# Filler matmuls on the tensor engine between the dependent steps of the last attention head

A Trainium2 kernel in raw Bass, reviewed for correctness before it was run.

## The reference

~~~python
import math
import jax, jax.numpy as jnp
from jax import lax
import numpy as np
D_MODEL = 1024
BATCH = 1
SEQ = 512
DEPTH = 2
DEC_BATCH = 8
DEC_SEQ = 1
PAST_LEN = 512
PAGE_SIZE = 128
M_HEADS = 4
M_HEAD_DIM = 128
G_HEADS = 4
G_KEY_DIM = 64
G_VAL_DIM = 128
G_GATE_RANK = 16
G_GATE_TAU = 16.0
A_HEADS = 8
A_QK_DIM = 64
A_V_DIM = 128
CHUNK = 64
Q_BLOCK = 128
FFN_HIDDEN = 2816
CONV_WIDTH = 3
NORM_EPS = 1e-6
N_REC_LAYERS = (DEPTH + 1) // 2
N_ATT_LAYERS = DEPTH // 2
M_W = M_HEADS * M_HEAD_DIM
GK_W = G_HEADS * G_KEY_DIM
GV_W = G_HEADS * G_VAL_DIM
REC_IN_SIZES = (M_W, M_W, M_W, M_W, M_HEADS, M_HEADS, GK_W, GK_W, GV_W, GV_W, G_GATE_RANK)
REC_IN_W = sum(REC_IN_SIZES)
REC_OUT_W = M_W + GV_W
A_QK_W = A_HEADS * 2 * A_QK_DIM
A_V_W = A_HEADS * A_V_DIM
ATT_IN_W = 2 * A_QK_W + A_V_W
kernel_name = 'hybrid_mlstm_gla_diffattn_convffn_step'
def rms_norm(x, gain):
    xf = x.astype(jnp.float32)
    y = xf * lax.rsqrt(jnp.mean(xf * xf, axis=-1, keepdims=True) + NORM_EPS)
    return (y * gain.astype(jnp.float32)).astype(x.dtype)
def _to_chunks(a, L):
    B, T, H = a.shape[:3]
    a = a.reshape((B, T // L, L, H) + a.shape[3:])
    return jnp.moveaxis(a, (1, 3), (0, 2))
def _from_chunks(a):
    a = jnp.moveaxis(a, (0, 2), (1, 3))
    return a.reshape((a.shape[0], a.shape[1] * a.shape[2]) + a.shape[3:])
def mlstm_chunkwise(q, k, v, i_pre, f_pre, c0, n0, m0):
    f32 = jnp.float32
    T = q.shape[1]
    L = CHUNK if T % CHUNK == 0 else T
    mask = jnp.tril(jnp.ones((L, L), dtype=bool))
    xs = (_to_chunks(q.astype(f32), L), _to_chunks(k.astype(f32), L), _to_chunks(v.astype(f32), L),
          _to_chunks(i_pre.astype(f32), L), _to_chunks(jax.nn.log_sigmoid(f_pre.astype(f32)), L))
    def step(carry, chunk):
        c, n, m = carry
        qc, kc, vc, ic, lfc = chunk
        b = jnp.cumsum(lfc, axis=-1)
        inter = b + m[..., None]
        intra = jnp.where(mask, b[..., :, None] - b[..., None, :] + ic[..., None, :], -jnp.inf)
        m_t = jnp.maximum(inter, jnp.max(intra, axis=-1))
        w_inter = jnp.exp(inter - m_t)
        s = jnp.einsum('bhtd,bhsd->bhts', qc, kc) * jnp.exp(intra - m_t[..., None])
        num = w_inter[..., None] * jnp.einsum('bhvk,bhtk->bhtv', c, qc) + jnp.einsum('bhts,bhsv->bhtv', s, vc)
        den = w_inter * jnp.einsum('bhk,bhtk->bht', n, qc) + jnp.sum(s, axis=-1)
        h = num / jnp.maximum(jnp.abs(den), jnp.exp(-m_t))[..., None]
        m_new = m_t[..., -1]
        w_end = jnp.exp(b[..., -1:] - b + ic - m_new[..., None])
        decay = jnp.exp(b[..., -1] + m - m_new)
        c_new = decay[..., None, None] * c + jnp.einsum('bhs,bhsv,bhsk->bhvk', w_end, vc, kc)
        n_new = decay[..., None] * n + jnp.einsum('bhs,bhsk->bhk', w_end, kc)
        return (c_new, n_new, m_new), h
    (c, n, m), hs = lax.scan(step, (c0.astype(f32), n0.astype(f32), m0.astype(f32)), xs)
    return _from_chunks(hs), c, n, m
def gla_chunked(q, k, v, log_a, s0):
    f32 = jnp.float32
    T = q.shape[1]
    L = CHUNK if T % CHUNK == 0 else T
    mask = jnp.tril(jnp.ones((L, L), dtype=bool))[:, :, None]
    xs = (_to_chunks(q.astype(f32), L), _to_chunks(k.astype(f32), L), _to_chunks(v.astype(f32), L),
          _to_chunks(log_a.astype(f32), L))
    def step(s, chunk):
        qc, kc, vc, lac = chunk
        bc = jnp.cumsum(lac, axis=2)
        o_inter = jnp.einsum('bhtk,bhkv->bhtv', qc * jnp.exp(bc), s)
        decay = jnp.exp(jnp.where(mask, bc[:, :, :, None, :] - bc[:, :, None, :, :], -jnp.inf))
        a = jnp.einsum('bhtk,bhsk,bhtsk->bhts', qc, kc, decay)
        o = o_inter + jnp.einsum('bhts,bhsv->bhtv', a, vc)
        b_end = bc[:, :, -1]
        s_new = jnp.exp(b_end)[..., None] * s + jnp.einsum('bhsk,bhsv->bhkv', kc * jnp.exp(b_end[:, :, None, :] - bc), vc)
        return s_new, o
    s, os_ = lax.scan(step, s0.astype(f32), xs)
    return _from_chunks(os_), s
def rec_mixer(h, w_in, b_mgate, w_gate_up, b_gate, m_norm_g, g_norm_g, w_out, c0, n0, m0, s0):
    B, T, _ = h.shape
    f32 = jnp.float32
    idx = np.cumsum(REC_IN_SIZES)[:-1].tolist()
    mq, mk, mv, mo, mi, mf, gq, gk, gv, gg, glr = jnp.split(h @ w_in, idx, axis=-1)
    heads = lambda a, nh: a.reshape(B, T, nh, -1)
    mi = mi + b_mgate[:M_HEADS]
    mf = mf + b_mgate[M_HEADS:]
    hm, c, n, m = mlstm_chunkwise(heads(mq, M_HEADS), heads(mk, M_HEADS) * M_HEAD_DIM ** -0.5,
                                  heads(mv, M_HEADS), mi, mf, c0, n0, m0)
    hm = rms_norm(hm, m_norm_g) * jax.nn.sigmoid(heads(mo, M_HEADS).astype(f32))
    log_a = jax.nn.log_sigmoid((glr @ w_gate_up + b_gate).astype(f32)) / G_GATE_TAU
    hg, s = gla_chunked(heads(gq, G_HEADS) * G_KEY_DIM ** -0.5, heads(gk, G_HEADS), heads(gv, G_HEADS),
                        heads(log_a, G_HEADS), s0)
    hg = rms_norm(hg, g_norm_g) * jax.nn.silu(heads(gg, G_HEADS).astype(f32))
    mix = jnp.concatenate([hm.reshape(B, T, M_W), hg.reshape(B, T, GV_W)], axis=-1).astype(h.dtype)
    return mix @ w_out, c, n, m, s
def att_project(h, w_in, q_g, k_g):
    B, T, _ = h.shape
    q, k, v = jnp.split(h @ w_in, [A_QK_W, 2 * A_QK_W], axis=-1)
    q = rms_norm(q.reshape(B, T, A_HEADS, 2, A_QK_DIM), q_g)
    k = rms_norm(k.reshape(B, T, A_HEADS, 2, A_QK_DIM), k_g)
    return q, k, v.reshape(B, T, A_HEADS, A_V_DIM)
def diff_attend(q, k, v, q_pos, k_pos, lam):
    s = jnp.einsum('bqhcd,bkhcd->bchqk', q, k).astype(jnp.float32) * A_QK_DIM ** -0.5
    s = jnp.where(q_pos[:, None] >= k_pos[None, :], s, -jnp.inf)
    p = jax.nn.softmax(s, axis=-1)
    a = p[:, 0] - lam * p[:, 1]
    return jnp.einsum('bhqk,bkhv->bqhv', a, v.astype(jnp.float32))
def prompt_diff_attention(q, k, v, lam):
    B, T = q.shape[:2]
    qb_len = Q_BLOCK if T % Q_BLOCK == 0 else T
    nb = T // qb_len
    qb = jnp.moveaxis(q.reshape((B, nb, qb_len) + q.shape[2:]), 1, 0)
    pos = jnp.arange(T).reshape(nb, qb_len)
    k_pos = jnp.arange(T)
    out = lax.map(lambda a: diff_attend(a[0], k, v, a[1], k_pos, lam), (qb, pos))
    return jnp.moveaxis(out, 0, 1).reshape(B, T, A_HEADS, A_V_DIM)
def att_output(a, lam_init, out_g, w_out):
    B, T = a.shape[:2]
    o = rms_norm(a, out_g) * (1.0 - lam_init)
    return o.reshape(B, T, A_V_W).astype(w_out.dtype) @ w_out
def conv_ffn(h, w_up, w_gate, conv_w, conv_b, w_down, buf):
    T = h.shape[1]
    u = h @ w_up
    g = h @ w_gate
    up = jnp.concatenate([buf.astype(u.dtype), u], axis=1)
    c = conv_b
    for j in range(CONV_WIDTH):
        c = c + conv_w[j] * up[:, j:j + T]
    y = (jax.nn.gelu(c) * g) @ w_down
    return y, up[:, -(CONV_WIDTH - 1):]
def setup_inputs(seed: int = 0) -> dict:
    key = jax.random.key(seed)
    keys = iter(jax.random.split(key, 48))
    def nrm(shape, scale):
        return jax.random.normal(next(keys), shape, jnp.float32) * scale
    def gain(shape):
        return 1.0 + nrm(shape, 0.02)
    n_pages = PAST_LEN // PAGE_SIZE
    n_pool = (DEC_BATCH * n_pages * 5) // 4
    page_table = jax.random.permutation(next(keys), n_pool)[: DEC_BATCH * n_pages]
    page_table = page_table.reshape(DEC_BATCH, n_pages).astype(jnp.int32)
    f_bias = jnp.linspace(3.0, 6.0, M_HEADS, dtype=jnp.float32)
    return {
        'x_prompt': nrm((BATCH, SEQ, D_MODEL), 1.0),
        'x_sample': nrm((DEC_BATCH, DEC_SEQ, D_MODEL), 1.0),
        'state_mlstm_C': nrm((N_REC_LAYERS, DEC_BATCH, M_HEADS, M_HEAD_DIM, M_HEAD_DIM), 1.0),
        'state_mlstm_n': nrm((N_REC_LAYERS, DEC_BATCH, M_HEADS, M_HEAD_DIM), 1.0),
        'state_mlstm_m': nrm((N_REC_LAYERS, DEC_BATCH, M_HEADS), 1.0),
        'state_gla_S': nrm((N_REC_LAYERS, DEC_BATCH, G_HEADS, G_KEY_DIM, G_VAL_DIM), 0.5),
        'state_ffn_conv': nrm((DEPTH, DEC_BATCH, CONV_WIDTH - 1, FFN_HIDDEN), 1.0),
        'cache_k': nrm((N_ATT_LAYERS, n_pool, PAGE_SIZE, A_HEADS, 2 * A_QK_DIM), 1.0),
        'cache_v': nrm((N_ATT_LAYERS, n_pool, PAGE_SIZE, A_HEADS, A_V_DIM), 1.0),
        'page_table': page_table,
        'norm_mix_g': gain((DEPTH, D_MODEL)),
        'norm_ffn_g': gain((DEPTH, D_MODEL)),
        'rec_w_in': nrm((N_REC_LAYERS, D_MODEL, REC_IN_W), D_MODEL ** -0.5),
        'rec_b_mgate': jnp.concatenate([nrm((N_REC_LAYERS, M_HEADS), 0.1),
                                        f_bias + nrm((N_REC_LAYERS, M_HEADS), 0.1)], axis=-1),
        'rec_w_gate_up': nrm((N_REC_LAYERS, G_GATE_RANK, GK_W), G_GATE_RANK ** -0.5),
        'rec_b_gate': nrm((N_REC_LAYERS, GK_W), 0.1),
        'rec_m_norm_g': gain((N_REC_LAYERS, M_HEAD_DIM)),
        'rec_g_norm_g': gain((N_REC_LAYERS, G_VAL_DIM)),
        'rec_w_out': nrm((N_REC_LAYERS, REC_OUT_W, D_MODEL), REC_OUT_W ** -0.5),
        'att_w_in': nrm((N_ATT_LAYERS, D_MODEL, ATT_IN_W), D_MODEL ** -0.5),
        'att_q_norm_g': gain((N_ATT_LAYERS, A_QK_DIM)),
        'att_k_norm_g': gain((N_ATT_LAYERS, A_QK_DIM)),
        'att_lambda_q1': nrm((N_ATT_LAYERS, A_QK_DIM), 0.1),
        'att_lambda_k1': nrm((N_ATT_LAYERS, A_QK_DIM), 0.1),
        'att_lambda_q2': nrm((N_ATT_LAYERS, A_QK_DIM), 0.1),
        'att_lambda_k2': nrm((N_ATT_LAYERS, A_QK_DIM), 0.1),
        'att_out_norm_g': gain((N_ATT_LAYERS, A_V_DIM)),
        'att_w_out': nrm((N_ATT_LAYERS, A_V_W, D_MODEL), A_V_W ** -0.5),
        'ffn_w_up': nrm((DEPTH, D_MODEL, FFN_HIDDEN), D_MODEL ** -0.5),
        'ffn_w_gate': nrm((DEPTH, D_MODEL, FFN_HIDDEN), D_MODEL ** -0.5),
        'ffn_conv_w': nrm((DEPTH, CONV_WIDTH, FFN_HIDDEN), CONV_WIDTH ** -0.5),
        'ffn_conv_b': nrm((DEPTH, FFN_HIDDEN), 0.02),
        'ffn_w_down': nrm((DEPTH, FFN_HIDDEN, D_MODEL), FFN_HIDDEN ** -0.5),
    }
def reference(x_prompt, x_sample, state_mlstm_C, state_mlstm_n, state_mlstm_m, state_gla_S, state_ffn_conv,
              cache_k, cache_v, page_table, norm_mix_g, norm_ffn_g, rec_w_in, rec_b_mgate, rec_w_gate_up,
              rec_b_gate, rec_m_norm_g, rec_g_norm_g, rec_w_out, att_w_in, att_q_norm_g, att_k_norm_g,
              att_lambda_q1, att_lambda_k1, att_lambda_q2, att_lambda_k2, att_out_norm_g, att_w_out,
              ffn_w_up, ffn_w_gate, ffn_conv_w, ffn_conv_b, ffn_w_down):
    f32 = jnp.float32
    yp, ys = x_prompt, x_sample
    bp_, db_ = x_prompt.shape[0], x_sample.shape[0]
    t_new = x_sample.shape[1]
    n_pages = page_table.shape[1]
    past = n_pages * PAGE_SIZE
    c_p, c_s, n_p, n_s, m_p, m_s, s_p, s_s = [], [], [], [], [], [], [], []
    k_p, k_s, v_p, v_s, f_p, f_s = [], [], [], [], [], []
    for layer in range(DEPTH):
        j = layer // 2
        hp = rms_norm(yp, norm_mix_g[layer])
        hs = rms_norm(ys, norm_mix_g[layer])
        if layer % 2 == 0:
            w = (rec_w_in[j], rec_b_mgate[j], rec_w_gate_up[j], rec_b_gate[j],
                 rec_m_norm_g[j], rec_g_norm_g[j], rec_w_out[j])
            op, c, n, m, s = rec_mixer(hp, *w,
                                       jnp.zeros((bp_, M_HEADS, M_HEAD_DIM, M_HEAD_DIM), f32),
                                       jnp.zeros((bp_, M_HEADS, M_HEAD_DIM), f32),
                                       jnp.zeros((bp_, M_HEADS), f32),
                                       jnp.zeros((bp_, G_HEADS, G_KEY_DIM, G_VAL_DIM), f32))
            c_p.append(c); n_p.append(n); m_p.append(m); s_p.append(s)
            os_, c, n, m, s = rec_mixer(hs, *w, state_mlstm_C[j], state_mlstm_n[j], state_mlstm_m[j], state_gla_S[j])
            c_s.append(c); n_s.append(n); m_s.append(m); s_s.append(s)
        else:
            lam_init = 0.8 - 0.6 * math.exp(-0.3 * layer)
            lam = (jnp.exp(jnp.sum(att_lambda_q1[j].astype(f32) * att_lambda_k1[j].astype(f32)))
                   - jnp.exp(jnp.sum(att_lambda_q2[j].astype(f32) * att_lambda_k2[j].astype(f32))) + lam_init)
            qp, kp, vp = att_project(hp, att_w_in[j], att_q_norm_g[j], att_k_norm_g[j])
            ap = prompt_diff_attention(qp, kp, vp, lam)
            qs, ks, vs = att_project(hs, att_w_in[j], att_q_norm_g[j], att_k_norm_g[j])
            past_k = cache_k[j, page_table].reshape(db_, past, A_HEADS, 2, A_QK_DIM).astype(ks.dtype)
            past_v = cache_v[j, page_table].reshape(db_, past, A_HEADS, A_V_DIM).astype(vs.dtype)
            kk = jnp.concatenate([past_k, ks], axis=1)
            vv = jnp.concatenate([past_v, vs], axis=1)
            as_ = diff_attend(qs, kk, vv, past + jnp.arange(t_new), jnp.arange(past + t_new), lam)
            op = att_output(ap, lam_init, att_out_norm_g[j], att_w_out[j])
            os_ = att_output(as_, lam_init, att_out_norm_g[j], att_w_out[j])
            k_p.append(kp.reshape(kp.shape[:3] + (2 * A_QK_DIM,))); v_p.append(vp)
            k_s.append(ks.reshape(ks.shape[:3] + (2 * A_QK_DIM,))); v_s.append(vs)
        yp = yp + op.astype(yp.dtype)
        ys = ys + os_.astype(ys.dtype)
        fw = (ffn_w_up[layer], ffn_w_gate[layer], ffn_conv_w[layer], ffn_conv_b[layer], ffn_w_down[layer])
        fp, bufp = conv_ffn(rms_norm(yp, norm_ffn_g[layer]), *fw,
                            jnp.zeros((bp_, CONV_WIDTH - 1, FFN_HIDDEN), yp.dtype))
        fs, bufs = conv_ffn(rms_norm(ys, norm_ffn_g[layer]), *fw, state_ffn_conv[layer])
        f_p.append(bufp); f_s.append(bufs)
        yp = yp + fp.astype(yp.dtype)
        ys = ys + fs.astype(ys.dtype)
    return (yp, ys,
            jnp.stack(c_p), jnp.stack(c_s), jnp.stack(n_p), jnp.stack(n_s), jnp.stack(m_p), jnp.stack(m_s),
            jnp.stack(s_p), jnp.stack(s_s),
            jnp.stack(k_p), jnp.stack(k_s), jnp.stack(v_p), jnp.stack(v_s),
            jnp.stack(f_p), jnp.stack(f_s))
_drawn_inputs = setup_inputs
def setup_inputs(seed=0):
    import zlib
    import numpy as np
    out = dict(_drawn_inputs(seed))
    spreads = {}
    factors = {'rec_m_norm_g': 5.813,
     'rec_g_norm_g': 5.55,
     'att_q_norm_g': 6.846,
     'att_k_norm_g': 3.492,
     'att_lambda_k2': 4.949,
     'att_out_norm_g': 6.357,
     'ffn_conv_b': 3.654}
    for name, (base, spread) in spreads.items():
        noise = np.random.default_rng([zlib.crc32(name.encode()), seed]).standard_normal(out[name].shape)
        drawn = base * np.exp(spread * noise) if base else spread * noise
        out[name] = __import__('jax').numpy.asarray(drawn.astype(out[name].dtype))
    for name, factor in factors.items():
        out[name] = (out[name] * factor).astype(out[name].dtype)
    return out
~~~

## The kernel before

This version passed the check below.

Parts that the change does not touch are left out, as marked.

~~~python
import math
from contextlib import ExitStack
import concourse.bass as bass
import numpy as np
from concourse import mybir
P = 128
D_MODEL, T, B = 1024, 512, 8
NT = T + B
HALF = NT // 2
KT = D_MODEL // P
M_HEADS, G_PAIRS, A_HEADS, A_QK = 4, 2, 8, 64
G_KEY = 64
FFN = 2816
FT = FFN // P
KD = FT // 2
PAGE, PAGES, POOL = 128, 4, 40
EPS = 1e-6
LC_M = 128
NC_M = T // LC_M
LC_G = 128
NC_G = T // LC_G
BLK, WIDE = 32, 64
FAR, NEAR = (64, 32), (16, 8, 4, 2)
LEVELS = FAR + NEAR
LAM_INIT = 0.8 - 0.6 * math.exp(-0.3)
NEG = -1e30
S_REC_IN = 29
S_OUT = 8
S_FFN = 2 * FT
S_DOWN = 16
RAW = 4
PHASES = [("rec_in", S_REC_IN, KT), ("rec_out", S_OUT, KT), ("ffn0", S_FFN, KT), ("down0", S_DOWN, KD),
          ("att_q", A_HEADS, KT), ("att_kv", 2 * A_HEADS, KT), ("att_out", S_OUT, KT), ("ffn1", S_FFN, KT), ("down1", S_DOWN, KD)]
FIRST_SLABS = [28, 0, 4, 8, 12]
HEAD_SLABS = [[13, 1, 5, 9, 24, 25], [14, 2, 6, 10, 26, 27], [15, 3, 7, 11, 16, 17], [18, 19, 20, 21, 22, 23]]
REC_TILES = FIRST_SLABS + sum(HEAD_SLABS, [])
PER_HEAD = len(HEAD_SLABS[0])
FIRST = {}
# ... lines 39 to 42 left out
N_SLABS = _n
PARAMS = [("g_mix0", KT), ("g_ffn0", KT), ("g_mix1", KT), ("g_ffn1", KT),
# ... lines 45 to 48 left out
CONSTS = [("ident", P), ("ones", P)]
CONSTS_REC = [("causal_T", P), ("ones_lo", P), ("ones_hi", P), ("near", (len(NEAR) + 2) * WIDE),
              ("reset_m", T), ("w_gate_up", G_PAIRS * P)]
CONSTS_ATT = [("causal", P), ("ones_half", P)]
# ... lines 53 to 66 left out
def build(nc, a):
    F32, F32R, I32 = mybir.dt.float32, mybir.dt.float32r, mybir.dt.int32
    ALU, ACT, AX = mybir.AluOpType, mybir.ActivationFunctionType, mybir.AxisListType
    V, S, G, TE = nc.vector, nc.scalar, nc.gpsimd, nc.tensor
    ds = bass.ds
    ctx = ExitStack()
    with ctx:
        END = 229344
# ... lines 75 to 81 left out
        def sem(name):
            return ctx.enter_context(nc.semaphore(name))
# ... lines 84 to 228 left out
        ps = ctx.enter_context(nc.psum_tensor("ps", [P, 8, 512], F32))
# ... lines 230 to 232 left out
        LATE_BANK = (0, 4, 2, 6, 0, 2, 4, 6)
# ... lines 234 to 244 left out
        IDENT, ONES = c_("ident"), c_("ones")
        F_OUT = FIRST["rec_out"]
# ... lines 247 to 345 left out
                else:
                    with sp.Fori(first, end) as i:
                        for s in range(4):
                            load_slab(name, nk, i, s)
            for n in range(2):
                sp.dma_start(x[:, 4 * n:4 * n + 4, :], a["x"][:, 4 * n:4 * n + 4, :]).then_inc(x_in[n], 16)
            sp.dma_start(cst[:, :], a["cst"]).then_inc(par_in, 16)
            sp.dma_start(par[:, :], a["par"]).then_inc(par_in, 16)
            load_phase("rec_in", (0, 1))
            sp.dma_start(crec[:, :], a["crec"]).then_inc(crec_in, 16)
            load_phase("rec_in", (1, 7))
            load_slab("rec_in", KT, 7, 0)
            load_phase("rec_out", (0, 1))
            load_phase("rec_out", (1, 2))
            load_phase("ffn0", (0, S_FFN // 4))
            load_phase("down0", (0, S_DOWN // 4))
            load_phase("att_q", (0, 1))
            sp.wait_ge(slab_done, FIRST["att_q"])
            sp.dma_start(ptab[:, :], a["page_table"]).then_inc(ptab_in, 16)
            sp.wait_ge(ptab_in, 16)
            def load_page(cache, buf, landed_, b, j, free=None):
                page = sp.value_load(ptab[0:1, ds(PAGES * b + j, 1)], min_val=0, max_val=POOL - 1)
                if free is not None:
                    wait(sp, *free)
                sp.dma_start(buf[:, j, :], a[cache][page]).then_inc(landed_[j], 16)
            load_phase("att_q", (1, 2))
            load_phase("att_kv", (0, 1))
            sp.wait_ge(slab_done, FIRST["att_kv"])
            for j in range(PAGES):
                load_page("cache_k", k_pages, k_in, 0, j)
            for j in range(PAGES):
                load_page("cache_v", v_pages, v_in, 0, j)
            load_phase("att_kv", (1, 2))
            def store_past(b, steps, r):
                wait(sp, steps, "orow", r)
                sp.dma_start(a["past"][b], o_row).then_inc(past_out, 16)
            def load_past(b0, b1):
                sp.wait_ge(past_out, 16 * b1)
                own = a["past"].rearrange("b (q p) n -> (b q) (p n)", p=32)[4 * b0:4 * b1, 0:2 * (4 * P + P)]
                own = own.rearrange("m (i y) -> m i y", i=2)[:, :, 0:4 * P].rearrange("m i (c n) -> m i c n", c=2)
                for i in range(2):
                    for c in range(2):
                        sp.dma_start(o_rows[16 * b0 + 2 * i + c:16 * b1:4, :], own[:, i, c, 0:P]).then_inc(past_in, 16)
            def sample_pages(h, slabs_):
                for j in range(PAGES):
                    load_page("cache_k", k_pages, k_in, h + 1, j, (oneD, f"mul{j}") if isinstance(h, int) else (aD, f"mul{j}", h))
                for s in range(2):
                    slabs_(s)
                for j in range(PAGES):
                    load_page("cache_v", v_pages, v_in, h + 1, j, (aP, "pv", h))
                store_past(h, aA, h)
            sample_pages(0, lambda u: load_slab("att_kv", KT, 0, 8 + u))
            with sp.Fori(0, (A_HEADS - 2) // 2) as i:
                for w in range(2):
                    sample_pages(2 * i + (1 + w), lambda u: load_slab("att_kv", KT, i, 10 + 2 * w + u))
            wait(sp, zD, "mul3")
            load_past(0, B - 1)
            store_past(B - 1, zA, 0)
            load_past(B - 1, B)
            load_slab("att_kv", KT, 0, 22)
            load_slab("att_kv", KT, 0, 23)
            load_phase("ffn1", (0, S_FFN // 4))
            load_phase("down1", (0, S_DOWN // 4))
        @block.tensor
        def _(pe):
            def multiply(name, hi, lo, i, s, bank, k_at, ks, first, last, ready=None, w_at=0, signal=True, free=None):
                f = FIRST[name]
                buf = (f + s) % 2
                pe.wait_ge(lo_split, 4 * i + (f + s + 1))
                if is_a_wait(4 * i + (f + s - 3)):
                    pe.wait_ge(drained, 4 * i + (f + s - 3))
                for k in range(ks):
                    if ready is not None:
                        pe.wait_ge(*ready(w_at + k))
                    w = slice((w_at + k) * P, (w_at + k + 1) * P)
                    for h in range(2):
                        for w_part, m_part in ((w_hi, hi), (w_hi, lo), (w_lo, hi)):
                            start = first and k == 0 and w_part is w_hi and m_part is hi
                            stop = last and k == ks - 1 and w_part is w_lo
                            ins = TE.matmul(half(bank, h), w_part[:, buf, w],
                                            m_part[:, k_at + k, h * HALF:(h + 1) * HALF], start=start, stop=stop)
                    if free is not None and k < ks - 1:
                        ins.then_inc(free, 1)
                if signal:
                    ins.then_inc(slab_done, 1)
            def first_slab(name, r, bank):
                ready = lambda k: (x_lo, KT * (r - 1) + k + 1)
                multiply(name, h_hi, h_lo, 0, 0, 0, 0, KT - 1, True, False, ready, signal=False)
                pe.wait_ge(summed, KT * r + KT - 1)
                for g in range(2):
                    ins = TE.matmul(half(bank, g), ONES, ssum[:, g * HALF:(g + 1) * HALF], start=True, stop=True)
                ins.then_inc(sP.sem, 1)
                multiply(name, h_hi, h_lo, 0, 0, 0, KT - 1, 1, False, True, ready, w_at=KT - 1)
            def project(name, n, done=0, hi=h_hi, lo=h_lo, last_tiles=None, rooted=None):
                def group(i, slabs=4):
                    for s in range(slabs):
                        if not (isinstance(i, int) and 4 * i + s < done):
                            if rooted is not None and isinstance(i, int) and 4 * i + s == done + 1:
                                wait(pe, sA, "rms", rooted)
                            multiply(name, hi, lo, i, s, 2 * s, 0, KT, True, True,
                                     free=last_tiles if isinstance(i, int) and 4 * i + s == n - 1 else None)
                groups = n // 4
                group(0)
                if groups > 2:
                    with pe.Fori(1, groups) as i:
                        group(i)
                elif groups == 2:
                    group(1)
                if n % 4:
                    group(groups, n % 4)
            def down(name, layer):
                with pe.Fori(0, S_DOWN // 4) as i:
                    for s in range(4):
                        wait(pe, fD, "lo", layer * FT + (KD * (s % 2 + 1) - 1))
                        multiply(name, a_hi, a_lo, i, s, 4 * (s // 2), KD * (s % 2), KD, s % 2 == 0, s % 2 == 1)
            def slab_part(n, buf, ks, bank, hi=h_hi, lo=h_lo):
                if ks[0] == 0:
                    pe.wait_ge(lo_split, n + 1)
                for k in ks:
                    w = slice(k * P, (k + 1) * P)
                    for g in range(2):
                        for w_part, m_part in ((w_hi, hi), (w_hi, lo), (w_lo, hi)):
                            ins = TE.matmul(half(bank, g), w_part[:, buf, w], m_part[:, k, g * HALF:(g + 1) * HALF],
                                            start=k == 0 and w_part is w_hi and m_part is hi,
                                            stop=k == KT - 1 and w_part is w_lo)
                if KT - 1 in ks:
                    ins.then_inc(slab_done, 1)
                return ins
            def norm(bank):
                pe.wait_ge(summed, KT - 1)
                for h in range(2):
                    TE.matmul(half(bank, h), ONES, ssum[:, h * HALF:(h + 1) * HALF], start=True, stop=False)
                pe.wait_ge(squared, KT)
                for h in range(2):
                    ins = TE.matmul(half(bank, h), ONES, sq[:, (KT - 1) % 2, h * HALF:(h + 1) * HALF], start=False, stop=True)
                ins.then_inc(nP.sem, 1)
            pe.wait_ge(par_in, 32)
            norm(6)
            for n in range(len(FIRST_SLABS)):
                if n == 4:
                    pe.wait_ge(drained, 3)
                    wait(pe, gtD, "a")
                    for c in range(NC_M):
                        ins = TE.transpose(ps[:, 5, 4 * c:4 * c + 4], a_row[0:4, c * P:(c + 1) * P], IDENT[0:4, 0:4])
                    ins.then_inc(gtP.sem, 1)
                multiply("rec_in", h_hi, h_lo, 0, n, 2 * (n % 4), 0, KT, True, True,
                         (lambda k: (nD.sem, nD.at(f"lo{k}"))) if n == 0 else None)
            def decay_up(p):
                for n in range(2):
                    ins = TE.matmul(half(6 * p, n), c_("w_gate_up")[64:80, p * P:(p + 1) * P],
                                    gates[64:80, n * HALF:(n + 1) * HALF], start=True, stop=True)
                ins.then_inc(lP.sem, 1)
            def v_chunks(p):
                for hh in range(2):
                    for c in range(NC_G):
                        ins = TE.transpose(ps[:, hh, c * P:(c + 1) * P], z[:, 20 + 2 * p + hh, c * P:(c + 1) * P], IDENT)
                ins.then_inc(vP.sem, 1)
            for h in range(M_HEADS):
                q, k, v = z[:, h, :], z[:, 4 + h, :], z[:, 8 + h, :]
                first = len(FIRST_SLABS) + PER_HEAD * h
                def part(j, k0=0, k1=KT):
                    n = first + j
                    if k0 == 0:
                        pe.wait_ge(drained, n)
                    slab_part(n, n % 2, range(k0, k1), 2)
                if h == 0:
                    pe.wait_ge(drained, len(FIRST_SLABS))
                    wait(pe, gtA, "acol")
                else:
                    wait(pe, mA, "abs", h - 1)
                for c in range(NC_M):
                    t = slice(c * P, (c + 1) * P)
                    ins = TE.matmul(ps[:, 7, t], k[:, t], q[:, t], start=True, stop=True)
                ins.then_inc(mP.sem, 1)
                part(0)
                if h:
                    wait(pe, mA, "rms", h - 1)
                for bank, rows in ((5, v), (4, k)):
                    for c in range(NC_M):
                        ins = TE.transpose(ps[:, bank, c * P:(c + 1) * P], rows[:, c * P:(c + 1) * P], IDENT)
                    ins.then_inc(mP.sem, 1)
                part(1)
                wait(pe, mD, "p", h)
                for c in range(NC_M):
                    t = slice(c * P, (c + 1) * P)
                    if c:
                        wait(pe, mD, f"cn{c - 1}", h)
                    TE.matmul(ps[:, 6, t], v_tok[:, c, :], e_mat[:, c, :], start=True, stop=c == 0)
                    ins = TE.matmul(ps[:, 7, t], ONES, e_mat[:, c, :], start=True, stop=c == 0) if c == 0 else None
                    if c:
                        TE.matmul(ps[:, 6, t], c_n[:, 0:P], q_w[:, t], start=False, stop=True)
                        TE.matmul(ps[:, 7, t], ONES, e_mat[:, c, :], start=True, stop=False)
                        ins = TE.matmul(ps[:, 7, t], c_n[:, P:2 * P], q_w[:, t], start=False, stop=True)
                    ins.then_inc(mP.sem, 1)
                    TE.matmul(ps[:, c % 2, 0:2 * P], k_tok[:, c, :], v_end[:, c, :, :].rearrange("p a v -> p (a v)"),
                              start=True, stop=True).then_inc(mP.sem, 1)
                    part(2, 2 * c, 2 * c + 2)
                part(3)
                if h == M_HEADS - 1:
                    wait(pe, mD, "cn3", h)
                    decay_up(0)
                wait(pe, mD, "nq", h)
                TE.matmul(ps[:, 6, 0:B], ONES, nq[:, :], start=True, stop=True).then_inc(mP.sem, 1)
                part(4)
                wait(pe, mA, "sq", h)
                wait(pe, mD, "kv", h)
                for n in range(2):
                    ins = TE.matmul(half(4, n), ONES, sq[:, 0, n * HALF:(n + 1) * HALF], start=True, stop=True)
                ins.then_inc(mP.sem, 1)
                if h < M_HEADS - 1:
                    part(5)
            decay_up(1)
            pe.wait_ge(drained, S_REC_IN - 1)
            slab_part(S_REC_IN - 1, (S_REC_IN - 1) % 2, range(KT // 2), 2).then_inc(early_free, 1)
            wait(pe, lD, "z0")
            wait(pe, lA, "abs0")
            v_chunks(0)
            slab_part(S_REC_IN - 1, (S_REC_IN - 1) % 2, range(KT // 2, KT), 2)
            def early(m, bank, step=1):
                n = F_OUT + m // 2
                pe.wait_ge(lo_split, n + 1)
                for t, (w_part, m_part) in enumerate(((w_hi, h_hi), (w_lo, h_hi), (w_hi, h_lo))):
                    if m == 0 and t == 2:
                        wait(pe, hD, "lo")
                    for k in range(KT // 2):
                        w = slice((m % 2 * 4 + k) * P, (m % 2 * 4 + k + 1) * P)
                        for g in range(2):
                            ins = TE.matmul(ps[:, bank + step * g, 0:HALF], w_part[:, n % 2, w],
                                            m_part[:, k, g * HALF:(g + 1) * HALF], start=t == 0 and k == 0,
                                            stop=t == 2 and k == KT // 2 - 1)
                ins.then_inc(slab_done if m % 2 else early_done, 1)
# ... lines 577 to 594 left out
            def sums_of(bank, hh):
                for n in range(2):
                    ins = TE.matmul(half(bank, n), ONES, sq[:, hh, n * HALF:(n + 1) * HALF], start=True, stop=True)
                ins.then_inc(oP.sem, 1)
            def near_levels(p, levels, at_bank):
# ... lines 600 to 617 left out
            def within(p):
# ... lines 619 to 644 left out
                for c in range(NC_G):
                    ins = TE.transpose(ps[:, 7, c * P:(c + 1) * P], g_kd[:, c * P:(c + 1) * P], IDENT)
                ins.then_inc(gP.sem, 1)
                wait(pe, gD, "n8", p)
# ... lines 649 to 732 left out
            HALVES = c_("ones_half")
# ... lines 734 to 737 left out
            def v_rows(steps):
                for c in range(4):
                    ins = TE.transpose(ps[:, 0, c * P:(c + 1) * P], vn[:, c * P:(c + 1) * P], IDENT)
                ins.then_inc(steps.sem, 1)
            slab = FIRST["att_kv"]
# ... lines 743 to 746 left out
            wait(pe, lamD, "prod")
            TE.matmul(ps[:, 5, 0:2], ONES[0:64, :], lam[0:64, 0:2], start=True, stop=True).then_inc(lamP.sem, 1)
            wait(pe, bA, "sqs")
            TE.matmul(ps[:, 6, 0:64], HALVES, qs_r[:, :, :].rearrange("p h b -> p (h b)"), start=True,
# ... lines 751 to 753 left out
            wait(pe, lamA, "exp")
            TE.transpose(ps[0:64, 5, 0:P], qs[:, :, :].rearrange("p h b -> p (h b)"), IDENT).then_inc(bP.sem, 1)
            wait(pe, bA, "sqq")
            sums(2, 0, bP)
# ... lines 758 to 771 left out
            def turned_rows(i, steps):
                for c in range(i + 1):
                    ins = TE.transpose(ps[:, 4, c * P:(c + 1) * P], a_att[:, i % 2, c * P:(c + 1) * P], IDENT)
                ins.then_inc(steps.sem, 1)
            def value_sums(u, i, steps):
                for c in range(i + 1):
                    ins = TE.matmul(ps[:, 5, i * P:(i + 1) * P], v_t2[:, u, c, :], at_t[:, i % 2, c * P:(c + 1) * P],
                                    start=c == 0, stop=c == i)
                ins.then_inc(steps.sem, 1)
            def turned_scores(steps):
                for j in range(PAGES):
                    ins = TE.transpose(ps[0:16, 6, j * P:(j + 1) * P], s_sc[:, j, :], IDENT)
                ins.then_inc(steps.sem, 1)
            def page_values(h, steps):
                for j in range(PAGES):
                    pe.wait_ge(v_in[j], 16 * h + 16)
                    for g in range(4):
                        ins = TE.matmul(ps[32 * g:32 * g + 4, 6, 0:2 * P], s_sc[:, j, 4 * g:4 * g + 4],
                                        v_pages[:, j, 2 * P * g:2 * P * (g + 1)], start=j == 0, stop=j == PAGES - 1)
                ins.then_inc(steps.sem, 1)
            def head(h, u, first=False):
                n = FIRST["att_kv"] + 2 * (h + 1)
                bufs = (FIRST["att_kv"] % 2, (FIRST["att_kv"] + 1) % 2)
                def part(s, k0, k1):
                    slab_part(n + s, bufs[s], range(k0, k1), 0, n_hi, n_lo)
                def scores(i):
                    score_rows(u, i, 2, aP)
                def turn(i):
                    if first:
                        wait(pe, oneD, f"a{i}")
                    else:
                        wait(pe, aD, f"a{i}", h)
                    if i:
                        wait(pe, aA, f"att{i - 1}", h)
                    turned_rows(i, aP)
                def values(i):
                    wait(pe, aA, f"att{i}", h)
                    value_sums(u, i, aP)
                if first:
                    wait(pe, bD, "kn")
                else:
                    wait(pe, aD, "kn", h - 1)
                scores(0)
                if first:
                    wait(pe, bA, "vt")
                else:
                    wait(pe, aA, "vt", h - 1)
                part(0, 0, 4)
                wait(pe, aA, "ex0", h)
                scores(1)
                part(0, 4, 5)
                if not first:
                    wait(pe, aD, "lall", h - 1)
                turn(0)
                part(0, 5, 8)
                wait(pe, aA, "ex1", h)
                scores(2)
                if not first:
                    wait(pe, aA, "orow", h - 1)
                wait(pe, aA, "sqq", h)
                sums(6, 0, aP)
                wait(pe, aA, "kr", h)
                part(1, 0, 1)
                values(0)
                part(1, 1, 2)
                wait(pe, aA, "ex2", h)
                scores(3)
                part(1, 2, 3)
                turn(1)
                part(1, 3, 4)
                turn(2)
                part(1, 4, 5)
                values(1)
                part(1, 5, 7)
                values(2)
                part(1, 7, 8)
                turn(3)
                if first:
                    wait(pe, oneD, "red3")
                else:
                    wait(pe, aD, "red3", h)
                wait(pe, aA, "rq", h)
                turned_scores(aP)
                wait(pe, aA, "vr", h)
                v_rows(aP)
                values(3)
                wait(pe, aD, "dmx", h)
                TE.matmul(ps[:, 7, 0:16], ONES[0:16, :], s_dm[0:16, :], start=True, stop=True).then_inc(aP.sem, 1)
                wait(pe, aA, "ex3", h)
                sums(2, 1, aP)
                wait(pe, aA, "sqo", h)
                TE.matmul(ps[:, 4, :], ONES, sq3[:, 2, 0:T], start=True, stop=True).then_inc(aP.sem, 1)
                wait(pe, aA, "se", h)
                page_values(h, aP)
                wait(pe, aD, "ls", h)
                wait(pe, aA, "ro", h)
                TE.matmul(ps[:, 4, 0:16], ONES, s_sum[:, :], start=True, stop=True).then_inc(aP.sem, 1)
            head(0, 0, first=True)
            with pe.Fori(0, (A_HEADS - 2) // 2) as i:
                for u in range(2):
                    head(2 * i + (1 + u), 1 - u)
            H = A_HEADS - 1
            f_out = FIRST["att_out"]
            def out_terms(s, g, ks, terms):
                for k in ks:
                    w = slice(k * P, (k + 1) * P)
                    for t in terms:
                        w_part, m_part = ((w_hi, n_hi), (w_lo, n_hi), (w_hi, n_lo))[t]
                        ins = TE.matmul(half(2 * s, g), w_part[:, (f_out + s) % 2, w],
                                        m_part[:, k, g * HALF:(g + 1) * HALF],
                                        start=k == 0 and t == 0, stop=k == KT - 1 and t == 2)
                return ins
            wait(pe, aD, "kn", H - 1)
            score_rows(1, 0, 2, zP)
            wait(pe, aA, "vt", H - 1)
            score_rows(1, 1, 0, zP)
            wait(pe, zA, "ex0")
            score_rows(1, 2, 2, zP)
            wait(pe, zA, "ex1")
            score_rows(1, 3, 0, zP)
            wait(pe, aD, "lall", H - 1)
            wait(pe, zD, "a0")
            turned_rows(0, zP)
            wait(pe, zA, "att0")
            value_sums(1, 0, zP)
            wait(pe, aA, "orow", H - 1)
            wait(pe, zD, "red3")
            turned_scores(zP)
            wait(pe, zD, "a1")
            turned_rows(1, zP)
            wait(pe, zD, "dmx")
            TE.matmul(ps[:, 7, 0:16], ONES[0:16, :], s_dm[0:16, :], start=True, stop=True).then_inc(zP.sem, 1)
            wait(pe, zA, "att1")
            value_sums(1, 1, zP)
            wait(pe, zD, "a2")
            turned_rows(2, zP)
            wait(pe, zA, "se")
            page_values(H, zP)
            wait(pe, zD, "a3")
            wait(pe, zA, "att2")
            turned_rows(3, zP)
            wait(pe, zD, "ls")
            TE.matmul(ps[:, 3, 0:16], ONES, s_sum[:, :], start=True, stop=True).then_inc(zP.sem, 1)
            value_sums(1, 2, zP)
            wait(pe, tG, "new1")
            TE.matmul(ps[:, 1, 0:P], ONES, s_new[:, :], start=True, stop=True).then_inc(tP.sem, 1)
            wait(pe, eA, "hi1")
            pe.wait_ge(lo_split, f_out + 2)
            out_terms(0, 0, range(KT - 1), (0, 1))
            wait(pe, zA, "att3")
            value_sums(1, 3, zP)
            out_terms(1, 0, range(4), (0, 1))
            wait(pe, zA, "sqo")
            TE.matmul(ps[:, 4, :], ONES, sq3[:, 2, 0:T], start=True, stop=True).then_inc(zP.sem, 1)
            out_terms(1, 0, range(4, KT - 1), (0, 1))
            pe.wait_ge(past_in, 8 * 16)
            wait(pe, zA, "orow")
            TE.transpose(ps[:, 6, 0:P], o_rows[:, :], IDENT).then_inc(tP.sem, 1)
            wait(pe, eD, "lo1")
            for s in range(2):
                out_terms(s, 0, range(KT - 1), (2,))
            wait(pe, tA, "sq")
            TE.matmul(ps[:, 7, 2 * P:2 * P + 64], ONES, s_r2[:, 0, :], start=True, stop=True).then_inc(tP.sem, 1)
            wait(pe, eD, "lo2")
            for s in range(2):
                out_terms(s, 0, range(KT - 1, KT), (0, 1, 2))
            wait(pe, tD, "lo")
            for s in range(2):
                out_terms(s, 1, range(KT), (0, 1, 2)).then_inc(slab_done, 1)
            project("att_out", S_OUT, done=2, hi=n_hi, lo=n_lo)
            pe.wait_ge(drained, FIRST["ffn1"] - 1)
            first_slab("ffn1", 3, 4)
            project("ffn1", S_FFN, done=1, rooted=2)
            down("down1", 1)
        def walk(eng, name, split, drain):
            nk = dict((n, k) for n, _, k in PHASES)[name]
            total = dict((n, s) for n, s, _ in PHASES)[name]
            loops = (total - 2) // 4
            def step(i, s, left=2):
                if left >= 2:
                    split(name, i, s + 2, nk)
                else:
                    order = [n for n, _, _ in PHASES]
                    after = order.index(name) + 1
                    if after < len(PHASES):
                        split(order[after], 0, 1 - left, PHASES[after][2])
                drain(i, s)
            peeled = {"ffn0": 1, "ffn1": 1, "down0": loops}.get(name, loops if loops == 1 else 0)
            for n in range(4 * peeled):
                step(n // 4, n % 4)
            if loops > peeled:
                with eng.Fori(peeled, loops) as i:
                    for s in range(4):
                        step(i, s)
            for n in range(4 * loops, total):
                step(loops, n - 4 * loops, total - 1 - n)
        @block.scalar
        def _(act):
            LN_EXP = "natural_log_exp_and_others"
            def rsqrt(out, total, n, steps, ln, r=0):
                S.activation(out, total, ACT.Ln, bias=eps[:, :], scale=1.0 / n).then_inc(steps.sem, 1)
                wait(act, steps, ln, r)
                return S.activation(out, out, ACT.Exp, scale=-0.5)
            def split(name, i, s, nk):
                n = FIRST[name] + s
                act.wait_ge(landed[n % RAW], 16 * (i + n // RAW + 1))
                if is_a_wait(4 * i + (n - 1)):
                    act.wait_ge(slab_done, 4 * i + (n - 1))
                S.copy(w_hi[:, n % 2, 0:nk * P], raw[:, n % RAW, 0:nk * P]).then_inc(hi_split, 1)
            def square(r, i, c):
                if c >= 2 or not isinstance(i, int) or i:
                    act.wait_ge(summed, 2 * i + (max(KT * r - 1, 0) + c - 1))
                xc = x[:, 2 * i + c, :] if isinstance(i, int) else x[:, ds(2 * i + c, 1), :].rearrange("p o t -> p (o t)")
                S.activation(sq[:, c % 2, :], xc, ACT.Square).then_inc(squared, 1)
            def high(gain, c):
                S.activation(h_hi[:, c, :], x[:, c, :], ACT.Copy, scale=p_(gain, c, 1)).then_inc(x_hi, 1)
            def out_squares(name, r, gain):
                def drain(i, s):
                    c = 4 * i + s
                    act.wait_ge(drained, FIRST[name] + c + 1)
                    high(gain, c)
                    square(r, 0, c)
                return drain
            def down_squares(name, r, gain):
                def drain(i, s):
                    if s % 2:
                        act.wait_ge(drained, 4 * i + (FIRST[name] + s + 1))
                        high(gain, 2 * i + s // 2)
                        square(r, i, s // 2)
                return drain
            def root(r, bank):
                wait(act, sP, "sum", r - 1)
                rsqrt(two(rstd[:, :]), pair(bank), D_MODEL, sA, "lr", r - 1).then_inc(sA.sem, 1)
            def norm(bank):
                wait(act, nP, "sum")
                wait(act, small, "eps")
                rsqrt(two(rstd[:, :]), pair(bank), D_MODEL, nA, "lr").then_inc(nA.sem, 1)
                for c in range(KT):
                    wait(act, nD, f"n{c}")
                    S.copy(h_hi[:, c, :], hn[:, c % 2, :]).then_inc(nA.sem, 1)
            def normed_high(i, s):
                n = 4 * i + s
                if 1 <= n <= KT // 2:
                    for c in (2 * n - 2, 2 * n - 1):
                        act.wait_ge(n_row, c + 1)
                        S.copy(n_hi[:, c, :], hn[:, c % 2, :]).then_inc(n_high, 1)
            def rec_step(n):
                act.wait_ge(slab_done, n + 1)
                out = gates[:, :] if REC_TILES[n] == 28 else z[:, REC_TILES[n], :]
                bank = 2 * (n % 4) if n < len(FIRST_SLABS) else 2
# ... lines 1022 to 1118 left out
            TAU = 1.0 / 16.0
# ... lines 1120 to 1167 left out
            Q_SCALE = float(G_KEY) ** -0.5
# ... lines 1169 to 1252 left out
            F_KV = FIRST["att_kv"]
            act.wait_ge(drained, F_KV)
            S.activation(qs_r[:, :, :], zq[:, :, T:NT], ACT.Square).then_inc(bA.sem, 1)
            act.wait_ge(catt_in, 16)
            S.copy(ident_r, IDENT)
            S.copy(mask_r, c_("causal")).then_inc(bA.sem, 1)
            wait(act, bP, "sqs")
# ... lines 1260 to 1335 left out
            H = A_HEADS - 1
# ... lines 1337 to 1389 left out
        def _(dve):
# ... lines 1391 to 1534 left out
            K_SCALE = float(P) ** -0.5
# ... lines 1536 to 1552 left out
            for h in range(M_HEADS):
# ... lines 1554 to 1565 left out
                for c in range(NC_M):
                    end = e_mat[:, c, P - 1:P]
                    V.tensor_scalar(v_end[:, c, 0, :], v_tok[:, c, :], end, K_SCALE, ALU.mult, ALU.mult)
                    ins = V.tensor_scalar(v_end[:, c, 1, :], ONES, end, K_SCALE, ALU.mult, ALU.mult)
                ins.then_inc(mD.sem, 1)
                wait(dve, mP, "scores", h)
# ... lines 1572 to 1853 left out
            def spread_least(steps):
                V.tensor_scalar(s_dm[0:16, :], IDENT[0:16, 0:16], s_m[0:16, :], None, ALU.mult).then_inc(steps.sem, 1)
            def page_shift(steps):
                V.tensor_tensor(s_sc[:, :, :], s_sc[:, :, :], cols_(ps[:, 7, 0:16], PAGES), ALU.subtract).then_inc(steps.sem, 1)
# ... lines 1858 to 1962 left out
            H = A_HEADS - 1
# ... lines 1964 to 2230 left out
def constants():
# ... lines 2232 to 2241 left out
    rec = {"causal_T": causal_t, "ones_lo": np.tile(lo, (P, 1)), "ones_hi": np.tile(~lo, (P, 1)),
           "near": np.concatenate(near, axis=1),
           "reset_m": np.tile(t % LC_M != 0, (P, 1))}
# ... lines 2245 to 2248 left out
def kernel(**inputs):
# ... lines 2250 to 2302 left out
    for n, t in arrays.items():
        aps[n] = nc.dram_tensor(f"in_{n}", t.shape, mybir.dt.from_np(t.dtype), kind="ExternalInput").ap()
    for n, shape in outs.items():
        aps[n] = nc.dram_tensor(f"out_{n}", shape, mybir.dt.float32, kind="ExternalOutput").ap()
    aps["rows"] = nc.dram_tensor("rows", (M_HEADS, 2, B, P), mybir.dt.float32, kind="Internal").ap()
    aps["q_rows"] = nc.dram_tensor("q_rows", (A_HEADS, B, P), mybir.dt.float32, kind="Internal").ap()
    aps["v_rows"] = nc.dram_tensor("v_rows", (2 * G_PAIRS, B, P), mybir.dt.float32, kind="Internal").ap()
    aps["gate_rows"] = nc.dram_tensor("gate_rows", (3, M_HEADS, T), mybir.dt.float32, kind="Internal").ap()
    aps["gate_s"] = nc.dram_tensor("gate_s", (M_HEADS, 3 * B), mybir.dt.float32, kind="Internal").ap()
    aps["past"] = nc.dram_tensor("past", (B, P, 2 * P), mybir.dt.float32, kind="Internal").ap()
# ... lines 2313 to 2330 left out
~~~

## The change

The last attention head has no projection left to run between its dependent steps, so the tensor engine idles while the other engines work. The change adds `keep_busy(n)`, which issues `n` matmuls of ONES by IDENT into a spare quarter of PSUM bank 7 whose result nobody uses. Calls of tuned length fill the waits of the tail, so that the array's clock stays at its full rate for the output projection. No semaphore is touched and no value used later is changed.

~~~diff
--- before.py
+++ after.py
@@ -457,8 +457,11 @@
                 with pe.Fori(0, S_DOWN // 4) as i:
                     for s in range(4):
                         wait(pe, fD, "lo", layer * FT + (KD * (s % 2 + 1) - 1))
                         multiply(name, a_hi, a_lo, i, s, 4 * (s // 2), KD * (s % 2), KD, s % 2 == 0, s % 2 == 1)
+            def keep_busy(n):
+                for _ in range(n):
+                    TE.matmul(ps[:, 7, 3 * P:4 * P], ONES, IDENT, start=True, stop=True)
             def slab_part(n, buf, ks, bank, hi=h_hi, lo=h_lo):
                 if ks[0] == 0:
                     pe.wait_ge(lo_split, n + 1)
                 for k in ks:
@@ -886,24 +889,29 @@
             wait(pe, aA, "vt", H - 1)
             score_rows(1, 1, 0, zP)
             wait(pe, zA, "ex0")
             score_rows(1, 2, 2, zP)
+            keep_busy(6)
             wait(pe, zA, "ex1")
             score_rows(1, 3, 0, zP)
+            keep_busy(4)
             wait(pe, aD, "lall", H - 1)
             wait(pe, zD, "a0")
             turned_rows(0, zP)
             wait(pe, zA, "att0")
             value_sums(1, 0, zP)
+            keep_busy(12)
             wait(pe, aA, "orow", H - 1)
             wait(pe, zD, "red3")
             turned_scores(zP)
+            keep_busy(5)
             wait(pe, zD, "a1")
             turned_rows(1, zP)
             wait(pe, zD, "dmx")
             TE.matmul(ps[:, 7, 0:16], ONES[0:16, :], s_dm[0:16, :], start=True, stop=True).then_inc(zP.sem, 1)
             wait(pe, zA, "att1")
             value_sums(1, 1, zP)
+            keep_busy(6)
             wait(pe, zD, "a2")
             turned_rows(2, zP)
             wait(pe, zA, "se")
             page_values(H, zP)
~~~

## The check

The check is the build for the chip, then a run in the instruction-level simulator with its race detector on. The run must end, and the outputs must be finite and agree with the reference within bounds. The ways it can end:

A. it passes
B. a data race: two accesses to the same memory (SBUF, PSUM or DRAM) that nothing orders, a PSUM bank conflict among them
C. a semaphore race: a wait that different increments can meet, or an increment or clear that is not ordered with a wait and can change what the wait sees
D. deadlock or hang: instructions wait on each other for ever, whether the build finds the cycle, the simulator stops, or the run times out
E. NaN or inf turns up in an output or on the way
F. wrong values: finite, but they differ from the reference by more than the check allows
G. a read of memory that was never written or still holds another tile's data, or an access out of bounds
H. the build refuses the kernel: no space, an operand or instruction that the hardware rules do not allow, or a check of the builder such as low-precision accumulation
I. the chip stops the program with an error

## The review, before the run

**Operands and shapes.** `TE.matmul(ps[:, 7, 3 * P:4 * P], ONES, IDENT, start=True, stop=True)` has a 128x128 stationary operand, a 128-column moving operand and a 128-column fp32 output inside one bank. Both operands come from `cst`, which the engine awaited with `pe.wait_ge(par_in, 32)`. Both are still used later: `TE.transpose(ps[:, 6, 0:P], o_rows[:, :], IDENT)` and `TE.matmul(ps[:, 3, 0:16], ONES, s_sum[:, :], ...)`. Their storage is therefore intact, and there is no uninitialised read.

**Semaphores.** The filler has no `then_inc`, so the `zP`, `tP` and `slab_done` counts are unchanged. The filler waits on nothing itself, so no new cycle can form. Deadlock and semaphore races are closed.

**Values.** Columns 384:512 of bank 7 have no reader in the shown tail. The other outputs in that bank are `ps[:, 7, 0:16]` and `ps[:, 7, 2 * P:2 * P + 64]`. `start=True` clears written-bits over the whole bank but leaves data alone. The 0:16 result is a complete single-matmul group, so its bytes survive. The s_r2 sum is issued after every filler and starts its own group.

**Bank 7, call by call.** Different columns are not enough. The Trainium skill's PSUM page says that a TensorE write and a VectorE read of one bank and quadrant collide even at disjoint columns. The filler writes all four quadrants.

- `keep_busy(6)` after `score_rows(1, 2, 2, zP)`: the previous head's last bank 7 write is its `s_dm` matmul, read by `page_shift`. That head ran `wait(pe, aA, "se", h)` before `page_values`, and the exponent needs the shifted scores, so that read is covered. The earlier `sums(6, 0, aP)`, which appears to cover banks 6 and 7, was closed by the "rq" wait. Likely safe.
- `keep_busy(4)` and `keep_busy(12)`: nothing new has entered bank 7. Safe.
- `keep_busy(5)` after `turned_scores(zP)`: DVE reads bank 6 here, and the tail's `s_dm` matmul has not been issued. Safe.
- `keep_busy(6)` after `value_sums(1, 1, zP)`: this one follows the tail's `TE.matmul(ps[:, 7, 0:16], ONES[0:16, :], s_dm[0:16, :], ...).then_inc(zP.sem, 1)`.

**The last call in detail.** That increment releases DVE to run `page_shift`, whose operand is `cols_(ps[:, 7, 0:16], PAGES)`, read on 128 partitions. Between the matmul and the filler, PE waits only on `wait(pe, zA, "att1")`.

By its use, att1 is ACT's copy of the rows that `turned_rows(1, zP)` put into bank 4. Those rows were issued before the `s_dm` matmul, so att1 should not depend on the shift. The waits that would cover the read come after the filler: `wait(pe, zA, "se")` does, and `wait(pe, zD, "a2")` may.

On timing, only two value matmuls, for c = 0 and 1, separate the `s_dm` matmul from six filler writes. The DVE read covers just 64 elements per partition but starts in the same interval. No program order separates them, and real overlap is likely.

The kernel elsewhere keeps concurrent traffic in separate banks. It alternates `ps[:, c % 2, 0:2 * P]` although both halves would fit one bank, and it holds `turned_rows` back until the previous att copy.

**Least trusted place.** The last `keep_busy(6)` against `page_shift`. The read by `page_shift` would be covered if ACT's order put "se" before "att1". The ACT lines are left out, but the later separate wait on "se" argues against that. It would also pass if the detector compared only byte ranges.

**Remaining risks.** Dtype refusal is unlikely, since ONES and IDENT share one constant tensor and both already feed matmuls or transposes. Back-to-back writes to one region by PE are in program order.

Chances: A 0.25, B 0.67, C 0.01, D 0.01, E 0.01, F 0.01, G 0.01, H 0.02, I 0.01.

Forecast: B

## The result

The version failed with a data race.

~~~text
PsumBankConflict: PSUM bank conflict (core 0): DVE READ(ps) and the earlier PE WRITE(ps) both use PSUM bank 7, partitions 0-31, and nothing orders them: the earlier instruction is PE instruction #7132 and engine DVE is only synchronized with PE instructions through #7124. Two engines may not access one 2048-byte PSUM bank within the same 32-partition quadrant at the same time, reads included and whether or not their bytes overlap (here partitions 0-127 on PE and 0-127 on DVE): the bank is one single-ported RAM per partition and the hardware does not arbitrate. On trn2 the NEFF runs to completion and NRT reports TRAINIUM_NC_ERROR_TYPE_PSUM_COLLISION (NRT_EXEC_COMPLETED_WITH_ERR, code 1004), a colliding read can return corrupted data and a colliding Activation or DVE write is mostly dropped; measured for every pairing of a PE write, an Activation read or write and a DVE read or write in one block, clean across quadrants and across banks. Order the two with a semaphore wait, or put them on different banks. (neuron-cc's scheduler fences such pairs, in a pass concourse does not run; Tile serializes the accesses to each PSUM bank.)
Prior Instruction I-5658 :  PE Matmult out=[dt.float32@ps_set+3968:[[4096, 128], [1, 128]]] in=[dt.float32@cst_50_set:[[256, 128], [1, 128]], dt.float32@cst_50_set+128:[[256, 128], [1, 128]]] start_tensor_calc=True stop_tensor_calc=True tile_size=(128, 128) tile_position=(0, 0) 
Current Instruction I-9874 : DVE TensorTensor wait:S[last_pe]>=9 out=[dt.float32@s_sc_145_set:[[64, 128], [1, 64]]] in=[dt.float32@s_sc_145_set:[[64, 128], [1, 64]], dt.float32@ps_set+3584:[[4096, 128], [0, 4], [1, 16]]] op=AluOpType.subtract  update:S[last_dve]++1
~~~

## The repair

A later version passed the same check. Against the failing version:

~~~diff
--- before.py
+++ after.py
@@ -452,21 +452,21 @@
                 elif groups == 2:
                     group(1)
                 if n % 4:
                     group(groups, n % 4)
             def down(name, layer):
                 with pe.Fori(0, S_DOWN // 4) as i:
                     for s in range(4):
                         wait(pe, fD, "lo", layer * FT + (KD * (s % 2 + 1) - 1))
                         multiply(name, a_hi, a_lo, i, s, 4 * (s // 2), KD * (s % 2), KD, s % 2 == 0, s % 2 == 1)
-            def keep_busy(n):
+            def keep_busy(n, bank):
                 for _ in range(n):
-                    TE.matmul(ps[:, 7, 3 * P:4 * P], ONES, IDENT, start=True, stop=True)
+                    TE.matmul(ps[:, bank, 3 * P:4 * P], ONES, IDENT, start=True, stop=True)
             def slab_part(n, buf, ks, bank, hi=h_hi, lo=h_lo):
                 if ks[0] == 0:
                     pe.wait_ge(lo_split, n + 1)
                 for k in ks:
                     w = slice(k * P, (k + 1) * P)
                     for g in range(2):
                         for w_part, m_part in ((w_hi, hi), (w_hi, lo), (w_lo, hi)):
                             ins = TE.matmul(half(bank, g), w_part[:, buf, w], m_part[:, k, g * HALF:(g + 1) * HALF],
                                             start=k == 0 and w_part is w_hi and m_part is hi,
@@ -884,39 +884,39 @@
                                         m_part[:, k, g * HALF:(g + 1) * HALF],
                                         start=k == 0 and t == 0, stop=k == KT - 1 and t == 2)
                 return ins
             wait(pe, aD, "kn", H - 1)
             score_rows(1, 0, 2, zP)
             wait(pe, aA, "vt", H - 1)
             score_rows(1, 1, 0, zP)
             wait(pe, zA, "ex0")
             score_rows(1, 2, 2, zP)
-            keep_busy(6)
+            wait(pe, aD, "lall", H - 1)
+            keep_busy(6, 4)
             wait(pe, zA, "ex1")
             score_rows(1, 3, 0, zP)
-            keep_busy(4)
-            wait(pe, aD, "lall", H - 1)
+            keep_busy(4, 4)
             wait(pe, zD, "a0")
             turned_rows(0, zP)
             wait(pe, zA, "att0")
             value_sums(1, 0, zP)
-            keep_busy(12)
+            keep_busy(12, 4)
             wait(pe, aA, "orow", H - 1)
             wait(pe, zD, "red3")
             turned_scores(zP)
-            keep_busy(5)
+            keep_busy(5, 4)
             wait(pe, zD, "a1")
             turned_rows(1, zP)
             wait(pe, zD, "dmx")
             TE.matmul(ps[:, 7, 0:16], ONES[0:16, :], s_dm[0:16, :], start=True, stop=True).then_inc(zP.sem, 1)
             wait(pe, zA, "att1")
             value_sums(1, 1, zP)
-            keep_busy(6)
+            keep_busy(6, 4)
             wait(pe, zD, "a2")
             turned_rows(2, zP)
             wait(pe, zA, "se")
             page_values(H, zP)
             wait(pe, zD, "a3")
             wait(pe, zA, "att2")
             turned_rows(3, zP)
             wait(pe, zD, "ls")
             TE.matmul(ps[:, 3, 0:16], ONES, s_sum[:, :], start=True, stop=True).then_inc(zP.sem, 1)
~~~

## Why

**The fault.** `keep_busy` always writes one place: `TE.matmul(ps[:, 7, 3 * P:4 * P], ONES, IDENT, start=True, stop=True)`. The call that causes the failure is the last one, `keep_busy(6)` after `value_sums(1, 1, zP)`.

The PE order there is as follows:

1. `TE.matmul(ps[:, 7, 0:16], ONES[0:16, :], s_dm[0:16, :], start=True, stop=True).then_inc(zP.sem, 1)`
2. `wait(pe, zA, "att1")`
3. `value_sums(1, 1, zP)`
4. `keep_busy(6)`

Step 1 releases DVE for the subtraction in `page_shift`, which reads `cols_(ps[:, 7, 0:16], PAGES)`. Nothing in steps 2 and 3 makes PE wait until that read is over.

**The message, decoded.**

- The write is at `ps_set+3968`, and 7 * 512 + 3 * 128 = 3968, so it is the filler's quarter of bank 7.
- The read is at `ps_set+3584`, which is 7 * 512, with pattern `[0, 4], [1, 16]` and `op=AluOpType.subtract`. That is `page_shift`.
- DVE's wait is `S[last_pe]>=9`. Counting `zP` with one increment per `score_rows` (its body is left out) gives four score rows, `turned_rows(0)`, `value_sums(1, 0)`, `turned_scores`, `turned_rows(1)` and then the `s_dm` matmul as the ninth.
- DVE is therefore synchronized through the `s_dm` matmul, which fits #7124. Two matmuls of `value_sums(1, 1, zP)` and six fillers make eight more, which gives #7132 if waits carry no number.

The columns 384:512 and 0:16 are disjoint. The rule applies to a bank and a 32-partition quadrant, and both accesses cover partitions 0-127.

**The other four calls.** They precede the `s_dm` matmul in PE program order, so this read is ordered after them. The message does not name them, and the printed lines give no sign of a conflict. The previous head's `page_shift` read of bank 7 lies before the "se" wait that PE passed in that head.

**The repair.** Giving `keep_busy` a `bank` argument and passing 4 in the last call removes the reported conflict. At that point the last output put into bank 4 for another engine to read is that of `turned_rows(1, zP)`, and PE has already passed `wait(pe, zA, "att1")`. That is the wait the repaired code relies on for the copy out of bank 4.

The other calls are also clean in bank 4. The fillers of 12 and 5 come after `wait(pe, zA, "att0")`. The first two come after `wait(pe, aD, "lall", H - 1)`.

Moving the "lall" wait up has nothing to do with bank 7. It is there because the first two fillers now write bank 4, which the previous head's last sum used: `TE.matmul(ps[:, 4, 0:16], ONES, s_sum[:, :], ...)`. The old code already took this wait before `turned_rows(0, zP)` wrote bank 4.

What the fillers leave in columns 384:512 is overwritten by `turned_rows(3, zP)`. The repair is a cure: each filler's write to bank 4 follows a wait on PE that, as far as the printed lines show, covers the earlier read of that bank, and the later version passed the check.

**Not settled.** Changing only the last call to bank 4, or moving it behind `wait(pe, zA, "se")`, should be enough by this reading (not run). The output shown names one failure and does not rule out others. Nothing shown measures whether the fillers keep the clock up, or what the earlier "lall" wait costs.

## On a chip

Yes, whenever the two accesses overlap in time: the Trainium skill's PSUM page reports that a TensorE write and a VectorE read in one bank and quadrant raise `PSUM_COLLISION` even at disjoint columns, and that colliding readers mostly get wrong data, with a smaller share of wrong elements for smaller reads than for a whole bank; here wrong elements could enter the shifted page scores. Whether they would overlap in this kernel on a chip is not shown; the simulator run shows only that nothing orders them.

## The review in hindsight

The review was right and named the pair that the tool reported. The deciding step was to judge the filler by bank and quadrant and go through the calls one at a time. For the last call it noticed that the `s_dm` matmul had just released `page_shift`, and that "Between the matmul and the filler, PE waits only on `wait(pe, zA, "att1")`".

It then argued that att1 concerns bank 4 and need not follow the shift, and that "se" comes only after the filler. The left-out ACT lines kept this from being proved, and the review said so. The run bears it out: the filler was issued before the DVE read.

Its clearance of the four earlier calls fits the message, since DVE was synchronized past them. Its "real overlap is likely" is neither shown nor refuted by the run.

## What to carry to other kernels

Work whose result nobody uses still occupies its PSUM bank. When a dummy matmul is added, list for each call site what another engine may be reading or writing anywhere in that bank and quadrant, because an unused column range gives no protection. For the bank chosen, check that other engines' earlier reads and writes are covered by waits that PE has already passed at that point, that no later access by another engine can start before the dummies end, and that no accumulation group is open there, since `start=True` clears the written-bits of the whole bank. If the bank changes, move the wait that guards its earlier users ahead of the first dummy, and check that what it waits for does not depend on PE work that now comes after it.
